# A change to a kernel

A Trainium2 kernel in raw Bass. Each change is traced through the code before it is run; then its result is given, and at the end why.

## The inputs

From the reference program:

~~~python
D_MODEL = 1024
BATCH = 1
SEQ = 256
DEPTH = 1
HEAD_DIM = 64
FOX_HEADS = 8
SWA_HEADS = 8
SWA_KV_HEADS = 2
SWA_GROUP = SWA_HEADS // SWA_KV_HEADS
WINDOW = 128
Q_BLOCK = 128
ROPE_THETA = 10000.0
N_GROUPS = 8
EXPERTS_PER_GROUP = 8
N_EXPERTS = N_GROUPS * EXPERTS_PER_GROUP
TOP_K = 2
D_EXPERT = D_MODEL // 2
MOE_BLOCK = 128
EPS = 1e-6
FOX_W = FOX_HEADS * HEAD_DIM
SWA_W = SWA_HEADS * HEAD_DIM
SWA_KV_W = SWA_KV_HEADS * HEAD_DIM
IN_SPLITS = (FOX_W, FOX_W, FOX_W, FOX_HEADS, SWA_W, SWA_KV_W, SWA_KV_W, D_MODEL, D_MODEL)
N_IN = sum(IN_SPLITS)
SPLIT_POINTS = tuple(int(v) for v in np.cumsum(IN_SPLITS)[:-1])
DEPTH_2 = 2
N_MIXERS = 2
N_MIX_HEADS = 12
W_MIX = N_MIX_HEADS * HEAD_DIM
N_MEM_HEADS = 4
W_MEM = N_MEM_HEADS * HEAD_DIM
N_MEM = 256
GMLP_CHUNK = 128
MOBA_BLOCK = 256
MOBA_TOPK = 3
MOBA_Q_BLOCK = 64
D_FF = int(math.ceil(8 * D_MODEL / 3 / 256) * 256)
ALPHA = (2.0 * DEPTH_2) ** 0.25
BETA = (8.0 * DEPTH_2) ** -0.25
LN_EPS = 1e-5
def setup_inputs(seed=0):
    out = dict(first_inputs(seed))
    for name, value in second_inputs(seed + 1).items():
        if name != "x":
            out[name + "_2"] = value
    return out
def setup_inputs(seed=0):
    import zlib
    import numpy as np
    out = dict(_drawn_inputs(seed))
    spreads = {}
    factors = {'b_gate': 4.441,
     'attn_sinks': 3.377,
     'b_group': 3.717,
     'b_expert': 4.104,
     'a_ln_v_g_2': 94.012,
     'a_ln_v_b_2': 94.418,
     'a_b_s_2': 9.187,
     'mem_2': 2.851,
     'w_mem_kv_2': 2.765}
    for name, (base, spread) in spreads.items():
        noise = np.random.default_rng([zlib.crc32(name.encode()), seed]).standard_normal(out[name].shape)
        drawn = base * np.exp(spread * noise) if base else spread * noise
        out[name] = __import__('jax').numpy.asarray(drawn.astype(out[name].dtype))
    for name, factor in factors.items():
        out[name] = (out[name] * factor).astype(out[name].dtype)
    return out
~~~

## The kernel

This version passes the check below. Parts that the changes do not touch are left out, as marked.

~~~python
import math
import numpy as np
import concourse.bass as bass
from concourse import mybir
F32 = mybir.dt.float32
F32R = mybir.dt.float32r
I32 = mybir.dt.int32
U32 = mybir.dt.uint32
ALU = mybir.AluOpType
ACT = mybir.ActivationFunctionType
X = mybir.AxisListType.X
P = 128
D = 1024
S = 256
KT = D // P
# ... lines 16 to 20 left out
EARLY = 44352
# ... lines 22 to 36 left out
class Signal:
# ... lines 38 to 40 left out
        self.at = {}
    def up(self, *points, by=1):
        self.n += by
        for point in points:
            self.at[point] = self.n
        return self.sem, by
    def of(self, point):
        return self.sem, self.at[point] if Signal.counted else self.at.get(point, 0)
    def now(self):
        return self.sem, self.n
    counted = False
class Blank:
    def then_inc(self, *a):
        return self
# ... lines 55 to 57 left out
class Lane:
# ... lines 59 to 61 left out
    def wait_ge(self, sem, value):
        if value > self.seen.get(sem.name, 0):
            self.seen[sem.name] = value
            if self.eng is not None:
                self.eng.wait_ge(sem, value)
# ... lines 67 to 100 left out
class Memory:
# ... lines 102 to 109 left out
        self.base = (self.nc.sbuf_base + 31) // 32 * 32
        self.sb("arena", ARENA)
        self.top = 0
    def region(self, name, n, at=None, dt=F32):
        if name not in self.views:
            if at is not None:
                self.top = at
            o = self.top
            self.top += n
            assert self.top <= ARENA, (name, self.top)
            self.views[name] = self.nc.alloc_sbuf_tensor_at(name, [P, n], dt, offset=self.base + 4 * o)[:, :]
        return self.views[name]
# ... lines 122 to 128 left out
class Bank:
    def __init__(self, t, was):
        self.t, self.was = t, was
class Psum:
# ... lines 133 to 136 left out
    def take(self, key, signal, point, hold=False):
        i = self.free.pop(0)
        was = self.emptied[i]
        self.emptied[i] = (signal, point)
        if not hold:
            self.free.append(i)
        self.where[key] = i
        return Bank(self.tensors[i], was[0].of(was[1]) if was else (signal.sem, 0))
# ... lines 145 to 150 left out
    def of(self, key):
        return self.tensors[self.where[key]]
# ... lines 153 to 158 left out
def cols(w, at, n=S):
# ... lines 160 to 164 left out
class Weights:
# ... lines 166 to 170 left out
        self.at = 0
# ... lines 172 to 193 left out
    def get(self, pe, view=None):
        i = self.at
        self.at += 1
        if i >= self.split:
            pe.wait_ge(*self.s_lo.of(i))
        view = view or self.chunks[i][0]
        return view(self.hi_[i % NB]), view(self.lo_[i % NB]), i
class Stream:
# ... lines 202 to 218 left out
    def lower_first(self, dve, half, signal):
        k = slice(half * (KT * S // 2), (half + 1) * (KT * S // 2))
# ... lines 221 to 230 left out
    def get(self, pe, lower=None):
        i = self.at
        self.at += 1
        pe.wait_ge(*(lower or self.s_lo).of(i))
        view = self.chunks[i][0]
        return view(self.hi[i % NH]), view(self.lo[i % NRAW]), i
# ... lines 237 to 245 left out
class Put:
    def __init__(self, first, dst, after=()):
        self.first, self.dst, self.after = first, dst, after
    def at(self, h0, nh, qt):
        return (slice(None), slice(self.first + h0 // 2, self.first + (h0 + nh) // 2), slice(qt * P, (qt + 1) * P))
def pair(t):
    return [w.rearrange("p (c s) -> p c s", s=S) for w in t]
def rows64(i):
    return slice(64 * i, 64 * i + 64)
def by_parity(n):
    return [list(range(0, n, 2)), list(range(1, n, 2))]
def memory_map(nc):
# ... lines 258 to 269 left out
    region = m.region
# ... lines 271 to 275 left out
    big_at = [EARLY, 0, m.free] + [i * SLOT for i in range(1, NS - 2)]
    assert EARLY + SLOT <= late
    m.big = [region(f"big{i}", SLOT, at) for i, at in enumerate(big_at)]
# ... lines 279 to 284 left out
    at = m.top
    m.oT = [region(f"oT{i}", KT * S, at - 2 * KT * S if i == 0 else None, F32R) for i in range(2)]
    at = m.top
# ... lines 288 to 295 left out
    at = m.top
# ... lines 297 to 301 left out
    m.vrow_a, m.vrow = region("vrow_a", P), region("vrow", P)
    assert m.top <= EARLY
    m.xn = region("xn", 2 * D, at)
    m.xn3 = m.xn.rearrange("p (t d) -> p t d", t=2)
    m.rot, m.ck = m.wsT[:, 0:2 * 640], m.kvmem[:, :]
    m.ckv = m.ck.rearrange("p (h s) -> p h s", h=8)
    m.xr = region("xr", 2 * D, free_m)
    m.memT = region("memT", KT * S)
    m.sel = [region(f"sel{i}", S) for i in range(2)]
    m.gsel = [region(f"gsel{i}", S) for i in range(2)]
    m.gselT = [region(f"gselT{i}", S) for i in range(2)]
    m.h2T = region("h2T", 2 * D)
    m.h2T4 = m.h2T.rearrange("p (t c s) -> p t c s", t=2, c=KT)
    m.xT_e = [region(f"xe{i}", KT * P, m.top - 2 * D if i == 0 else None) for i in range(2)]
    m.junk = region("junk", D)
    m.sil, m.gp, m.gT = region("sil", 512, m.top - D), region("gp", 512), region("gT", 512)
    m.yy = region("yy", 2 * D)
    m.ys = [m.yy[:, i * D:(i + 1) * D] for i in range(2)]
    m.lg = region("lg", 2 * 72)
    m.zb = region("zb", 2 * D)
    m.rr = region("rr", 1280)
    assert m.top <= EARLY
    m.z3 = m.zb.rearrange("p (t d) -> p t d", t=2)
    half = KT * S
    m.raw_b_at = [SLOT + i * half for i in range(NRAW - 1)] + [m.free]
    m.raw_b = [region(f"raw_b{i}", half, at) for i, at in enumerate(m.raw_b_at)]
# ... lines 328 to 334 stand in the diff
    m.osb_b = [region(f"o_b{i}", 512) for i in range(2)]
    m.qmT = region("qmT", 2 * S)
    assert m.top <= m.free
    side = free_m + 4 * D
    m.uT = region("uT", 6 * S, side)
    m.gb = [region(f"gb{i}", D) for i in range(2)]
    m.lvg, m.lvb = region("lvg", WM, side + 6 * S), region("lvb", WM, side + 6 * S + D)
    mix = side + 6 * S + 2 * D
    m.vg, m.vh = region("vg", 2 * WM, mix), region("vh", 2 * WM)
    m.g_fin = m.zb[:, 0:D]
# ... lines 345 to 350 stand in the diff
    return m
class Signals:
    def __init__(self, nc):
        self.nc, self.by_name, self.round_end = nc, {}, None
        self.ring_a = [Signal(nc, f"s_a_ring{i}") for i in range(NR)]
        self.ring_m = [Signal(nc, f"s_m_ring{i}") for i in range(NS + 1)]
        self.ring_b = [Signal(nc, f"s_b_ring{i}") for i in range(NRAW)]
    def __getitem__(self, name):
        if name not in self.by_name:
            self.by_name[name] = Signal(self.nc, f"s_{name}")
        return self.by_name[name]
    def in_round(self):
        return [s for n, s in self.by_name.items() if n[0:2] in ("m_", "r_")] + self.ring_m
    def restart(self):
        for s in [*self.by_name.values(), *self.ring_a, *self.ring_m, *self.ring_b]:
            s.n = 0
class Attention:
    def __init__(self, s, tag, buf, jobs, base, n_out, hold=0):
        self.jobs, self.base, self.hold = jobs, base, hold
        self.p, self.pt, self.o = buf
        self.units = [(job, hs) for job in jobs for hs in job.units]
        self.out_at = {}
        for job in jobs:
            for k in range(len(job.groups)):
                self.out_at[job.name, k] = n_out + len(self.out_at)
        self.end, self.n_out = base + len(self.units), n_out + len(self.out_at)
# ... lines 377 to 390 left out
def pe_attend(pe, ps, a, ident, fill):
    for step in [*a.steps(), len(a.units) + 4]:
        if step % 2 == 0 and step < len(a.units):
            two = a.units[step:step + 2]
            bs = [ps.take(("score", a.base + step + i), *((a.s_exps if job.mask is None else a.s_masked), a.base + step + i))
                  for i, (job, _) in enumerate(two)]
# ... lines 397 to 401 left out
            for i in range(len(two[0][1])):
                parts = [job.score(hs[i], job.qt, w) for _, hs in two]
                for k in range(len(parts[0])):
                    for b, part in zip(bs, parts):
                        pe.wait_ge(*b.was)
                        last = pe.matmul(b.t[:, i * w:(i + 1) * w], part[k][0], part[k][1],
                                         start=(k == 0), stop=(k == len(part) - 1))
            last.then_inc(*a.s_score.up(a.base + step))
        for go in fill.get(step, ()):
            go()
        if 0 <= step - 2 < len(a.units):
# ... lines 413 to 415 left out
            b = ps.take(("p", a.base + u), a.s_p_out, a.base + u)
            pe.wait_ge(*b.was)
# ... lines 418 to 421 left out
        for job, k in a.ripe(step):
            h0, nh = job.groups[k]
            n = a.out_at[job.name, k]
            b = ps.take(("o turned", n), a.s_o_lo, n)
            pe.wait_ge(*b.was)
# ... lines 427 to 430 left out
        if 0 <= step - 3 < len(a.units):
# ... lines 432 to 434 left out
            for i, h in enumerate(hs):
                k = h // PER_BANK
                n = a.out_at[job.name, k]
                if ("o", n) not in job.opened:
                    job.opened[("o", n)] = ps.take(("o", n), a.s_o_out, n, hold=True)
                    pe.wait_ge(*job.opened[("o", n)].was)
# ... lines 441 to 449 left out
def act_attend(act, ps, a, fill):
    for step in [*a.steps(), len(a.units) + 4]:
        if step % 2 == 0 and step < len(a.units):
            for u in range(step, min(step + 2, len(a.units))):
# ... lines 454 to 462 left out
                for i, h in enumerate(hs):
# ... lines 464 to 469 left out
        for go in fill.get(step, ()):
            go()
        for job, k in a.ripe(step):
            h0, nh = job.groups[k]
            n = a.out_at[job.name, k]
            h3, _ = pair(job.put.dst)
# ... lines 476 to 478 left out
def dve_attend(dve, ps, a, fill):
    for step in [*a.steps(), len(a.units) + 4]:
        if step % 2 == 0 and step < len(a.units):
            for u in range(step, min(step + 2, len(a.units))):
# ... lines 483 to 486 left out
                pick = slice(hs[0], hs[-1] + 1, hs[1] - hs[0])
                nm = job.nm[:, pick]
                dve.wait_ge(*a.s_score.of(a.base + u // 2 * 2))
                if job.mask is None:
                    dve.tensor_reduce(nm, s3, X, ALU.max, negate=True).then_inc(*a.s_masked.up(("max", a.base + u)))
                    dve.wait_ge(*a.s_masked.now())
                    dve.tensor_scalar(nm, nm, SCALE, None, ALU.mult).then_inc(*a.s_peak.up(a.base + u))
                else:
                    if u >= 4:
                        dve.wait_ge(*a.s_p_turned.of(a.base + u - 4))
                    dve.scalar_tensor_tensor(p3, s3, SCALE, job.mask.unsqueeze(1).broadcast_to([P, nh, w]), ALU.mult,
                                             ALU.add).then_inc(*a.s_masked.up(a.base + u))
                    dve.wait_ge(*a.s_masked.now())
                    if job.sinks is None:
                        dve.tensor_reduce(nm, p3, X, ALU.max, negate=True).then_inc(*a.s_peak.up(a.base + u))
                    else:
                        dve.tensor_reduce(nm, p3, X, ALU.max, negate=True).then_inc(*a.s_masked.up(("max", a.base + u)))
# ... lines 504 to 506 left out
                        if a.last(u):
                            dve.wait_ge(*a.s_peak.now())
                            dve.tensor_tensor(job.rc, job.sinks[:, 0:job.heads], job.nm, ALU.add).then_inc(
                                *a.s_sink.up(a.base + u))
        for go in fill.get(step, ()):
# ... lines 512 to 520 left out
        for job, k in a.ripe(step):
            h0, nh = job.groups[k]
            n = a.out_at[job.name, k]
            h3, l3 = pair(job.put.dst)
# ... lines 525 to 530 left out
        if 0 <= step - 3 < len(a.units) and a.last(step - 3):
# ... lines 532 to 535 left out
            if job.sinks is not None:
                dve.tensor_tensor(job.sm, job.sm, rc, ALU.add).then_inc(*a.s_masked.up(("sum", a.base + u)))
# ... lines 538 to 541 left out
            for k, (h0, nh) in enumerate(job.groups):
# ... lines 543 to 549 left out
class Program:
# ... lines 551 to 559 left out
        self.ps = Psum(m.banks)
# ... lines 561 to 593 left out
    def sp_first(self):
# ... lines 595 to 610 left out
        for dst, src in ((m.wr3[:, :, 0:8], T["w_group"][0].rearrange("(p c) n -> p c n", c=KT)),
# ... lines 612 to 615 left out
            sp.dma_start(dst, src).then_inc(*s["router"].up("all", by=16))
# ... lines 617 to 675 left out
        for w, n, base in ((m.iota32, 32, -FAR), (m.iota64, 64, 0)):
# ... lines 677 to 695 left out
    def across(self, w, src, name, evicted, ready):
        pe = self.pe
        wh, wl, i = w.get(pe)
        sh, sl = pair(src)
        b = self.ps.take(name, evicted, name)
        pe.wait_ge(*b.was)
        for c in range(KT):
            pe.wait_ge(*ready[0].of((ready[1], c // 2)))
            for j in range(2):
                n = slice(j * P, (j + 1) * P)
                last = pe.mm3(b.t[:, j * S:(j + 1) * S], wh[:, c, n], wl[:, c, n], sh[:, c, :], sl[:, c, :],
                              c + j == 0, c + j == KT)
        last.then_inc(*w.s_used.up(i, name))
    def down(self, w, src, name, evicted, ready):
        pe = self.pe
        wh, wl, i = w.get(pe)
        sh, sl = pair(src)
        b = self.ps.take(name, evicted, name)
        pe.wait_ge(*b.was)
        for c in range(KT):
            pe.wait_ge(*ready[0].of((ready[1], c // 2)))
            for t in range(2):
                at = slice(t * P, (t + 1) * P)
                last = pe.mm3(b.t[:, t * S:(t + 1) * S], sh[:, c, at], sl[:, c, at], wh[:, c, :], wl[:, c, :],
                              c + t == 0, c + t == KT)
        last.then_inc(*w.s_used.up(i, name))
    def onto(self, w, banks, src, name, emptied, ready, c0, begin, end, tag=None, between=None):
        pe = self.pe
        wh, wl, i = w.get(pe)
# ... lines 725 to 727 left out
        for c, t, h in order:
            if len(banks) < 4:
                banks.append(self.ps.take((name, len(banks)), emptied, (name, len(banks)), hold=True))
                pe.wait_ge(*banks[-1].was)
            for signal, point in ready(c):
                pe.wait_ge(*signal.of(point))
            n, half = slice(t * P, (t + 1) * P), slice(h * 512, (h + 1) * 512)
            last = pe.mm3(banks[2 * t + h].t[:, :], sh[:, c0 + c, n], sl[:, c0 + c, n], wh[:, c, half], wl[:, c, half],
# ... lines 736 to 743 left out
    def pe_first(self):
        pe, ps, m, s, w = self.pe, self.ps, self.m, self.s, self.w_a
        b = ps.take("an", s["vec"], "attn")
# ... lines 747 to 749 left out
        bs = [ps.take(("xn", c), s["hT"], ("w", c // 2)) for c in range(0, KT, 2)]
        for t in range(2):
            pe.wait_ge(*s["xn"].of(t))
            for c in range(0, KT, 2):
                b3 = bs[c // 2].t[:, :].rearrange("p (c s) -> p c s", c=2)
# ... lines 755 to 760 left out
        for n in ("q0", "q1"):
            self.across(w, m.hT, n, s["evicted"], hT)
        b = ps.take("vec", s["vec"], "all")
        pe.wait_ge(*b.was)
        pe.wait_ge(*s["vrow"].of("all"))
        pe.transpose(b.t[:, 0:88], m.vrow[0:88, :], m.ident[0:88, 0:88]).then_inc(*s["vec_turned"].up("all"))
        for n in ("k0", "k1"):
            self.across(w, m.hT, n, s["evicted"], hT)
        for n in ("v0", "v1"):
            self.down(w, m.hT, n, s["evicted"], hT)
        wh, wl, i = w.get(pe)
        sh, sl = pair(m.hT)
        for t in range(2):
            b = ps.take(("pf", t), s["evicted"], ("pf", t))
            pe.wait_ge(*b.was)
            for c in range(KT):
                at = slice(t * P, (t + 1) * P)
                last = pe.mm3(b.t[:, 0:264], sh[:, c, at], sl[:, c, at], wh[:, c, :], wl[:, c, :], c == 0, c == KT - 1)
# ... lines 779 to 781 left out
        def gate(i):
            return lambda: self.across(w, m.hT, ("gate", i), s["evicted"], hT)
        gate(0)()
        b = ps.take("forget", s["forget"], "all")
        pe.wait_ge(*b.was)
# ... lines 787 to 796 left out
        def turn_rotated():
            for t in range(2):
                b = ps.take(("rot", t), s["rot_out"], t)
                pe.wait_ge(*b.was)
# ... lines 801 to 804 left out
            b = ps.take(("rot", "k"), s["rot_out"], "k")
            pe.wait_ge(*b.was)
# ... lines 807 to 810 left out
        def onward(k, i):
            wh, wl, chunk = w.get(pe, by_four)
            pe.wait_ge(*s["o_lo"].of(("swa1" if k else "fox1", 0)))
            for j in range(0, 4, 2):
                b = ps.take(("on", k, i, j), s["gated"], ("read", k, i, j))
                pe.wait_ge(*b.was)
                for h in range(2):
                    n = slice((j + h) * P, (j + h + 1) * P)
                    for c in range(4):
                        last = pe.mm3(b.t[:, h * S:(h + 1) * S], wh[:, c, n], wl[:, c, n], oh3[:, 4 * k + c, :],
# ... lines 821 to 829 left out
        def turn_x(t):
            pe.wait_ge(*s["x_attended"].of(("x1", 2 * t + 1)))
            xk = m.x3[:, t, :].rearrange("p (n k) -> p k n", k=8)
            for h in range(2):
                b = ps.take(("h2", t, h), self.copied(t, h), (t, h))
                pe.wait_ge(*b.was)
# ... lines 836 to 838 left out
        def logits(t, h):
            if h == 0:
                b = ps.take(("logits", t), s["route"], ("lg", t))
                pe.wait_ge(*b.was)
# ... lines 843 to 858 left out
        bs = [ps.take(("mem", c), s["memT"], c) for c in range(0, KT, 2)]
        for t in range(2):
            pe.wait_ge(*s["mem"].of("all"))
            for c in range(0, KT, 2):
                pe.wait_ge(*bs[c // 2].was)
                b3 = bs[c // 2].t[:, :].rearrange("p (c s) -> p c s", c=2)
# ... lines 865 to 871 left out
        b = ps.take("count", s["route"], "pos")
        pe.wait_ge(*b.was)
# ... lines 874 to 878 left out
        b = ps.take("most", s["rounds"], "max")
        pe.wait_ge(*b.was)
# ... lines 881 to 887 left out
    def pe_gather(self, q, k0, s_gathered, s_xe):
        pe, ps, m = self.pe, self.ps, self.m
        xr4 = m.xr.rearrange("p (t k n) -> p t k n", t=2, k=8)
        s3 = m.sel[q % 2].rearrange("p (t n) -> p t n", t=2)
        b = ps.take(("xe", q, k0), s_xe, (q, k0))
        pe.wait_ge(*b.was)
# ... lines 894 to 898 left out
    def pe_turn_g(self, q):
        pe, ps, m, s = self.pe, self.ps, self.m, self.s
        g3 = m.gsel[q % 2].rearrange("p (t n) -> p t n", t=2)
        b = ps.take(("gselT", q), s["m_gselT"], q)
        pe.wait_ge(*b.was)
# ... lines 904 to 910 left out
    def act_first(self):
        act, ps, m, s, w = self.act, self.ps, self.m, self.s, self.w_a
# ... lines 913 to 927 left out
        def evict(name, dst, src):
            act.wait_ge(*s["used"].of(name))
            act.copy(dst, src).then_inc(*s["evicted"].up(name))
        at = [0]
# ... lines 932 to 984 left out
        def sigmoids():
            act.wait_ge(*s["evicted"].now())
            for i in range(2):
                at_ = slice(i * 8 * S, (i + 1) * 8 * S)
# ... lines 989 to 992 left out
        for i in range(2):
            split()
            for j in (0, 2):
                at_ = slice((4 * i + j) * S, (4 * i + j + 2) * S)
# ... lines 997 to 1029 left out
    def dve_split(self, dst, gain, off, tmp, turned, s_hi, s_w, name, midway=None):
# ... lines 1031 to 1037 left out
        for c in range(0, KT, 2):
# ... lines 1039 to 1041 left out
            for i in range(2):
                of = 0.0 if off is None else m.vec[:, off + c + i:off + c + i + 1]
                last = dve.tensor_scalar(w[:, i * S:(i + 1) * S], src[:, i * S:(i + 1) * S],
                                         m.vec[:, gain + c + i:gain + c + i + 1], of, ALU.mult, ALU.add)
# ... lines 1046 to 1048 left out
            h, l = (z[:, c * S:(c + 2) * S] for z in dst)
# ... lines 1050 to 1053 left out
    def dve_first(self):
        dve, ps, m, s, w = self.dve, self.ps, self.m, self.s, self.w_a
# ... lines 1056 to 1068 left out
        at = [0]
# ... lines 1070 to 1081 left out
        dve.tensor_tensor(z.rearrange("p (t h) -> p t h", t=2), self.pj3[:, :, 0:8],
                          self.bfb.unsqueeze(1).broadcast_to([P, 2, 8]), ALU.add).then_inc(*s["lf"].up("z"))
# ... lines 1084 to 1086 left out
        dve.tensor_scalar(az, az, 1.0, None, ALU.add).then_inc(*s["lf"].up("plus"))
# ... lines 1088 to 1100 left out
        dve.tensor_scalar(rn, ang, 1.0 / (2 * math.pi), rnd_, ALU.mult, ALU.add).then_inc(*rope.up("turns"))
        dve.wait_ge(*rope.now())
        dve.tensor_scalar(rn, rn, -rnd_, None, ALU.add).then_inc(*rope.up("whole"))
        c1v, c2v = 6.28125, 0.001934051513671875
        for cv in (c1v, c2v, 2 * math.pi - c1v - c2v):
            dve.wait_ge(*rope.now())
            dve.scalar_tensor_tensor(ang, rn, -cv, ang, ALU.mult, ALU.add).then_inc(*rope.up(("rest", cv)))
# ... lines 1108 to 1111 left out
        dve.tensor_scalar(ang, ang, math.pi / 2, None, ALU.add).then_inc(*rope.up("quarter"))
# ... lines 1113 to 1115 left out
        dve.tensor_tensor(ang, ang, rn, ALU.add).then_inc(*rope.up("under"))
# ... lines 1117 to 1130 left out
        for t in range(2):
# ... lines 1132 to 1141 left out
            for at_, i, j, op in ((0, 0, 1, ALU.subtract), (32, 2, 3, ALU.add)):
# ... lines 1143 to 1150 left out
        def fox_part(i):
            split()
            dve.wait_ge(*s["sigmoid"].of(1))
            for j in (0, 2):
                at_ = slice((4 * i + j) * S, (4 * i + j + 2) * S)
# ... lines 1156 to 1164 left out
        for i in range(2):
            split()
            for j in (0, 2):
                at_ = slice((4 * i + j) * S, (4 * i + j + 2) * S)
# ... lines 1169 to 1174 left out
                dve.tensor_tensor(gs, gs, m.gates[:, at_], ALU.add).then_inc(*s["gated"].up(("sum", i, j)))
# ... lines 1176 to 1183 left out
        def add(t, h):
            xs = m.x3[:, t, h * 512:(h + 1) * 512]
            dve.wait_ge(*s["used"].of(("x1", 2 * t + h)))
            dve.tensor_tensor(xs, ps.of(("x1", 2 * t + h))[:, :], xs, ALU.add).then_inc(
                *s["x_attended"].up(("x1", 2 * t + h)))
        lg3 = m.lg.rearrange("p (t n) -> p t n", t=2)
        def biased(t):
            dve.wait_ge(*s["logits"].of(t))
            dve.scalar_tensor_tensor(lg3[:, t, :], ps.of(("logits", t))[:, 0:72], r[t], m.brt, ALU.mult,
                                     ALU.add).then_inc(*s["route"].up(("lg", t)))
        add(0, 0)
        add(0, 1)
        add(1, 0)
        self.dve_mean("h", 0)
        self.copy_x(dve.tensor_copy, 0, 1)
        add(1, 1)
# ... lines 1200 to 1206 left out
    def dve_mean(self, tag, t):
        dve, m, s = self.dve, self.m, self.s
        dve.wait_ge(*s["rms_act"].of(("sum", tag, t)))
        dve.tensor_scalar(m.tiny(f"r1_{tag}{t}"), m.tiny(f"ss_{tag}{t}"), 1.0 / D, EPS, ALU.mult, ALU.add).then_inc(
# ... lines 1211 to 1268 left out
    def load_m(self, sp, i):
# ... lines 1270 to 1273 left out
        else:
            for j in range(2):
                n = slice(j * SLOT // 2, (j + 1) * SLOT // 2)
# ... lines 1277 to 1293 left out
    def dve_route(self):
        dve, ps, m, s, v = self.dve, self.ps, self.m, self.s, self.route
# ... lines 1296 to 1320 left out
        dve.tensor_reduce(v["es"], v["tmp"].rearrange("p (a g) -> p a g", g=8), X, ALU.add).then_inc(*route.up("es"))
# ... lines 1322 to 1332 left out
        dve.scalar_tensor_tensor(v["eid3"], v["gif"].unsqueeze(2).broadcast_to([P, 2, 2]), 8.0, v["tif3"], ALU.mult,
                                 ALU.add).then_inc(*route.up("eid"))
# ... lines 1335 to 1340 left out
        dve.tensor_tensor(v["A3"], pick4[:, :, 0, :], pick4[:, :, 1, :], ALU.add).then_inc(*route.up("A"))
# ... lines 1342 to 1346 left out
        dve.scalar_tensor_tensor(v["pos"], ps.of("count")[:, 0:128], -float(FAR), v["Am"], ALU.add, ALU.mult).then_inc(
# ... lines 1348 to 1354 left out
        dve.tensor_reduce(mxc, ps.of("most")[:, 0:64], X, ALU.max).then_inc(*done.up("max"))
# ... lines 1356 to 1358 left out
        dve.tensor_reduce(rfl, cap8, X, ALU.add).then_inc(*done.up("sum"))
# ... lines 1360 to 1362 left out
        dve.tensor_reduce(v["se"], v["eg"], X, ALU.add).then_inc(*route.up("se"))
        own()
        dve.wait_ge(*s["route_act"].of("e2"))
        dve.scalar_tensor_tensor(v["gt3"][:, :, 0], v["e2"], 1.0, v["se"], ALU.add, ALU.mult).then_inc(*route.up("sum"))
# ... lines 1367 to 1374 left out
        dve.tensor_tensor(v["G3"], ga4[:, :, 0, :], ga4[:, :, 1, :], ALU.add).then_inc(*route.up("G"))
# ... lines 1376 to 1380 left out
        at = 4 * (q % NQ)
# ... lines 1382 to 1389 left out
        at = 4 * (q % NQ)
# ... lines 1391 to 1397 left out
        dve, ps, m = self.dve, self.ps, self.m
# ... lines 1399 to 1412 left out
    def pe_round(self):
        pe, ps, m, s = self.pe, self.ps, self.m, self.s
# ... lines 1415 to 1417 left out
        def combine(q):
# ... lines 1419 to 1421 left out
            for t in range(2):
                for h in range(2):
                    b = ps.take(("combine", q, t, h), s["m_x"], (q, t, h))
                    pe.wait_ge(*b.was)
                    pe.matmul(b.t[:, :], m.gselT[n][:, t * P:(t + 1) * P], m.ys[n][:, h * 512:(h + 1) * 512],
                              start=True, stop=True).then_inc(*s["m_combine"].up((q, t, h)))
        def memory(layer):
# ... lines 1429 to 1431 left out
            b = ps.take(("km", layer), s["m_kv_out"], ("k", layer))
            pe.wait_ge(*b.was)
# ... lines 1434 to 1438 left out
            b = ps.take(("vm", layer), s["m_kv_out"], ("v", layer))
            pe.wait_ge(*b.was)
# ... lines 1441 to 1460 left out
        for q in range(NQ):
            n = q % 2
            xe = m.xT_e[n].rearrange("p (k n) -> p k n", k=8)
            h1 = ps.take(("h1", q), s["m_silu"], q, hold=True)
            h3 = ps.take(("h3", q), s["m_gated"], q, hold=True)
            pe.wait_ge(*h1.was)
            pe.wait_ge(*h3.was)
# ... lines 1468 to 1488 left out
            b = ps.take(("hT", q), s["m_hT"], q)
            pe.wait_ge(*b.was)
# ... lines 1491 to 1496 left out
            if q == 3:
                wsr, chunk = self.get_m()
                for i in range(0, 12, 3):
                    b = ps.take(("ws", i), s["m_ws"], i)
                    pe.wait_ge(*b.was)
# ... lines 1502 to 1504 left out
            two = [ps.take(("y", q, h), s["m_y" if q + 1 < NQ else "c_y"], (q, h)) for h in range(2)]
            for b in two:
                pe.wait_ge(*b.was)
            pe.wait_ge(*s["m_hT"].of(q))
            if q + 1 < NQ:
                each, chunk = self.get_four()
                for h, b in enumerate(two):
# ... lines 1512 to 1518 left out
            for r in range(4):
                w, i = self.get_m()
                for h, b in enumerate(two):
# ... lines 1522 to 1528 left out
    def act_round(self):
        act, ps, m, s = self.act, self.ps, self.m, self.s
        act.wait_ge(*s["rounds"].of("all"))
        for q in range(NQ):
# ... lines 1533 to 1536 left out
            act.activation(m.sil, ps.of(("h1", q))[:, :], ACT.Silu).then_inc(*s["m_silu"].up(q))
# ... lines 1538 to 1555 left out
        act, ps, m, s = self.act, self.ps, self.m, self.s
# ... lines 1557 to 1561 left out
    def dve_round(self):
        dve, ps, m, s = self.dve, self.ps, self.m, self.s
        dve.wait_ge(*s["rounds"].of("all"))
        def combine(q):
            for t in range(2):
                for h in range(2):
# ... lines 1568 to 1571 left out
                    dve.tensor_tensor(xs, ps.of(("combine", q, t, h))[:, :], xs, ALU.add).then_inc(
# ... lines 1573 to 1600 left out
    def between_rounds(self):
        nc, pe, act, dve, ps, m, s, v = self.nc, self.pe, self.act, self.dve, self.ps, self.m, self.s, self.route
# ... lines 1603 to 1608 left out
        for i, (t, h) in enumerate(((0, 0), (0, 1), (1, 0), (1, 1))):
            pe.matmul(ps.tensors[others[i]][:, :], m.gselT[q % 2][:, t * P:(t + 1) * P],
                      m.ys[q % 2][:, h * 512:(h + 1) * 512], start=True, stop=True).then_inc(*s["r_combine"].up((t, h)))
        for i, (t, h) in enumerate(((0, 0), (0, 1), (1, 0), (1, 1))):
# ... lines 1613 to 1615 left out
            dve.tensor_tensor(xs, ps.tensors[others[i]][:, :], xs, ALU.add).then_inc(*s["r_x"].up((t, h)))
# ... lines 1617 to 1626 left out
        self.ps = Psum(m.banks)
        dve.tensor_scalar(v["pos"], v["pos"], -float(CAP), None, ALU.add).then_inc(*s["r_pos"].up("next"))
# ... lines 1629 to 1636 left out
    def last_plan(self):
# ... lines 1638 to 1641 left out
        for layer, (wi, order) in enumerate(((T["a_w_in_2"][0], (3, 4, 5, 6, 0, 1, 2)),
# ... lines 1643 to 1651 left out
        self.w_b = Stream(m, chunks, s.ring_b, s["hi_b"], s["lo_b"], s["used_b"])
# ... lines 1653 to 1677 left out
    def sp_last(self):
# ... lines 1679 to 1687 left out
        for dst, src in ((m.lvg, T["a_ln_v_g_2"][0]), (m.lvb, T["a_ln_v_b_2"][0])):
            sp.dma_start(dst, src.partition_broadcast(P)).then_inc(*s["lv"].up("all", by=16))
        sp.wait_ge(*s["m_sel"].of(("gsel", NQ - 1)))
        for k in range(2):
            sp.dma_start(m.bsb[64 * k:64 * k + 64, :].rearrange("p (c t) -> p c t", c=6),
                         T["a_b_s_2"][0].rearrange("(c k) t -> k c t", k=2)[k].partition_broadcast(64)).then_inc(
                             *s["bs"].up("all", by=16))
# ... lines 1695 to 1708 left out
        for j, (t, h) in enumerate(((0, 0), (0, 1), (1, 0), (1, 1))):
            n = slice(h * 512, (h + 1) * 512)
# ... lines 1711 to 1714 left out
    def pe_last(self):
        pe, ps, m, s, w = self.pe, self.ps, self.m, self.s, self.w_b
        def turn(n, t):
            for h in range(2):
                b = ps.take(("z", n, t, h), s["xT"], (n, t, h))
                pe.wait_ge(*s["x_b"].of((n, t, h)))
                pe.wait_ge(*b.was)
# ... lines 1722 to 1725 left out
        xh, xl = pair(m.xT)
        def rows_tile(b, wh, wl, n, t, midway=None):
            at = slice(t * P, (t + 1) * P)
            for c in range(KT):
                if midway and c == KT // 2:
                    midway()
                pe.wait_ge(*s["xT"].of((n, t, c // 4)))
                last = pe.mm3(b[:, t * S:(t + 1) * S], xh[:, c, at], xl[:, c, at], wh[:, c, :], wl[:, c, :],
                              c == 0, c == KT - 1)
            return last
        def lead(n, three):
            got = []
            for k, (name, evicted) in enumerate(three):
                wh, wl, i = w.get(pe, s["lo_first"] if n + k == 0 else None)
                b = ps.take(name, evicted, name, hold=True)
                pe.wait_ge(*b.was)
                rows_tile(b.t, wh, wl, n, 0, (lambda: turn(n, 1)) if k == 2 else
                          (lambda: pe.wait_ge(*w.s_lo.of(0))) if n + k == 0 else None)
                got.append((name, b.t, wh, wl, i))
            for name, b, wh, wl, i in got:
                rows_tile(b, wh, wl, n, 1).then_inc(*s["used_b"].up(i, name))
                ps.let(name)
        def by_rows_(name, evicted, n):
            wh, wl, i = w.get(pe)
            b = ps.take(name, evicted, name)
            pe.wait_ge(*b.was)
            rows_tile(b.t, wh, wl, n, 0)
            rows_tile(b.t, wh, wl, n, 1).then_inc(*s["used_b"].up(i, name))
        def across(name, evicted, n):
            wh, wl, i = w.get(pe)
            b = ps.take(name, evicted, name)
            pe.wait_ge(*b.was)
            pe.wait_ge(*s["xT"].of((n, 1, 1)))
            for c in range(KT):
                for j in range(2):
# ... lines 1761 to 1766 stand in the diff
            order = [(c, h) for h in range(2) for c in range(2)] if end else [(c, h) for c in range(2) for h in range(2)]
            at = slice(t * P, (t + 1) * P)
            for c, h in order:
                k = 2 * t + h
                if k not in banks:
                    b = ps.take((name, k), s["z"], (name, k), hold=True)
                    pe.wait_ge(*b.was)
                    banks[k] = b.t[:, :]
                for signal, point in ready(c0 + c, t):
                    pe.wait_ge(*signal.of(point))
                half = slice(h * 512, (h + 1) * 512)
                last = pe.mm3(banks[k], sh[:, c0 + c, at], sl[:, c0 + c, at], wh[:, c, half], wl[:, c, half],
                              begin and c == 0, end and c == 1)
                if end and c == 1:
                    ps.let((name, k))
                    if h == 0:
                        last.then_inc(*s["used_b"].up((name, k)))
            return last
        def onto(banks, src, name, c0, begin, ready):
            wh, wl, i = w.get(pe)
            onto_tile((wh, wl), banks, src, name, c0, 0, begin, False, ready)
            onto_tile((wh, wl), banks, src, name, c0, 1, begin, False, ready).then_inc(*s["used_b"].up(i))
        def tail(n, banks, name, parts):
            got = []
            def first():
                src, c0, ready = parts[len(got)]
                wh, wl, i = w.get(pe)
                end = len(got) == len(parts) - 1
                last = onto_tile((wh, wl), banks, src, name, c0, 0, False, end, ready)
                if end:
                    last.then_inc(*s["used_b"].up((name, 1)))
                got.append(((wh, wl), i))
            def rest():
                while len(got) < len(parts):
                    first()
                for k, (src, c0, ready) in enumerate(parts):
                    wl_, i = got[k]
                    end = k == len(parts) - 1
                    onto_tile(wl_, banks, src, name, c0, 1, False, end, ready).then_inc(
                        *s["used_b"].up(i, *([(name, 3)] if end else [])))
                    if k == 1 and n < 4:
                        turn(n, 0)
            return first, rest
        def turn_f(layer, i):
            b = ps.take(("ft", layer, i), s["f_lo"], (layer, i))
            pe.wait_ge(*b.was)
            pe.wait_ge(*s["f"].of(("u", layer, i)))
            for j in range(2):
                for t in range(2):
                    last = pe.transpose(b.t[:, j * S + t * P:j * S + (t + 1) * P],
                                        m.sg[i][:, t * S + j * P:t * S + (j + 1) * P], m.ident[:, :])
            last.then_inc(*s["f_turned"].up((layer, i)))
        def ffn(layer):
            n, name, banks = 2 * layer + 1, ("ffn", layer), {}
            lead(n, [(("g", layer, 0), s["silu"]), (("u", layer, 0), s["f"]), (("g", layer, 1), s["silu"])])
            by_rows_(("u", layer, 1), s["f"], n)
            def part(i):
# ... lines 1824 to 1833 stand in the diff
            tail(n + 1, banks, name, [part(i) for i in range(self.n_f - 3, self.n_f)])[1]()
        q = NQ - 1
        for t in range(2):
            for h in range(2):
                b = ps.take(("c", t, h), s["c_x"], (t, h))
                pe.wait_ge(*b.was)
                pe.wait_ge(*s["c_y"].of((q, h)))
                pe.wait_ge(*s["m_gselT"].of(q))
                pe.matmul(b.t[:, :], m.gselT[q % 2][:, t * P:(t + 1) * P], m.ys[q % 2][:, h * 512:(h + 1) * 512],
                          start=True, stop=True).then_inc(*s["c_out"].up((t, h)))
        turn(0, 0)
        ev = s["evicted_b"]
        lead(0, [(("v", 0, i), s["gelu"]) for i in range(3)])
        across(("qm", 0), ev, 0)
        across(("uT", 0), ev, 0)
        def spatial():
            for i in range(0, 12, 4):
                b = ps.take(("sp", i), s["mixed"], ("read", i), hold=True)
                pe.wait_ge(*b.was)
                b4 = b.t[:, :].rearrange("p (c t s) -> p c t s", c=2, t=2)
                for t in range(2):
                    pe.wait_ge(*s["vh"].of(t))
                    for c in range(2):
                        for k in range(2):
                            h = i + 2 * c + k
                            last = pe.matmul(b4[64 * k:64 * k + 64, c, t, :], self.vh3[:, t, h * 64:h * 64 + 64],
                                             m.wsT[:, h * P:(h + 1) * P], start=True, stop=True)
                last.then_inc(*s["spatial"].up(i))
        fill = {0: [lambda: across(("uT", 1), ev, 0)], 2: [lambda: across(("uT", 2), ev, 0)], 3: [spatial]}
# ... lines 1863 to 1870 left out
        across(("qm", 1), ev, 2)
        banks1 = {}
        def outs(c, t):
            return [(s["o_lo_b"], (f"moba{c // 2}{t}" if c < 6 else f"mem1{t}", 0))]
        fill = {4 * i + 2 * k: [lambda i=i, name=name: across((name, 1, i), ev, 2)]
                for i in range(3) for k, name in enumerate("qk")}
        first, rest = tail(3, banks1, ("mix", 1), [(cat, c0, outs) for c0 in (0, 2, 4)])
        fill.update({13: [lambda: onto(banks1, cat, ("mix", 1), 6, True, outs)], 16: [first], 19: [first]})
        pe_attend(pe, ps, self.moba, m.ident, fill)
        rest()
        ffn(1)
    def act_last(self):
        act, ps, m, s, w = self.act, self.ps, self.m, self.s, self.w_b
        at = [0]
        def split(n=NH):
            w.upper(act, at[0] + n)
            at[0] += 1
        def split_x(n, t, halves=(0, 1)):
            for h in halves:
                act.wait_ge(*s["z_turned"].of((n, t, h)))
                act.copy(pair(m.xT)[0][:, 4 * h:4 * h + 4, t * P:(t + 1) * P],
                         ps.of(("z", n, t, h))[:, :].rearrange("p (c s) -> p c s", c=4)).then_inc(
                             *s["xT_hi"].up((n, t, h)))
        def evict(name, dst, tiles=False):
            src = ps.of(name)[:, :]
# ... lines 1896 to 1904 stand in the diff
                act.wait_ge(*s["f_turned"].of((layer, i)))
                act.copy(m.fT[i][0], ps.of(("ft", layer, i))[:, :]).then_inc(*s["f_hi"].up((layer, i)))
                return
            act.wait_ge(*s["f"].of(("u", layer, i)))
            act.copy(m.fT[i % 3][0], m.sg[i % 2]).then_inc(*s["f_hi"].up((layer, i)))
        def ffn(layer):
            for i in range(2):
                split()
                silu(layer, i)
                split()
            upper_f(layer, 0)
            for i in range(2, self.n_f):
                split()
                if i == 2:
                    upper_f(layer, 1)
                silu(layer, i)
                split()
                upper_f(layer, i)
                if i < self.n_f - 1:
                    split()
            self.act_warm(ACT.Sqrt)
        def root(n, t):
            r1 = m.tiny(f"r1_{n}{t}")
            act.wait_ge(*s["stat"].of((n, t, "var")))
            act.activation(r1, r1, ACT.Sqrt).then_inc(*s["root"].up((n, t)))
# ... lines 1930 to 1965 left out
        for i in range(3):
            split()
            act.wait_ge(*s["used_b"].of(("v", 0, i)))
# ... lines 1969 to 1977 left out
        def gelu_u():
            for i in range(3):
                at_ = slice(2 * i * S, (2 * i + 2) * S)
# ... lines 1981 to 1984 left out
        for i in range(0, 12, 4):
            at_ = slice((i // 2) * S, (i // 2 + 2) * S)
# ... lines 1987 to 1993 left out
        def heads(name, i):
            dst = {"q": m.qb, "k": m.kb}
            split()
            evict((name, 1, i), dst[name][:, 2 * i * S:(2 * i + 2) * S])
# ... lines 1998 to 2002 left out
        fill = {4 * i + 2 * k: [lambda i=i, name=name: heads(name, i)] for i in range(3) for k, name in enumerate("qk")}
# ... lines 2004 to 2009 left out
    def dve_last(self):
        dve, ps, m, s, w = self.dve, self.ps, self.m, self.s, self.w_b
        at = [0]
# ... lines 2013 to 2015 left out
        def lower_x(n, t, halves=(0, 1)):
            for h in halves:
                blocks = slice(4 * h, 4 * h + 4), slice(t * P, (t + 1) * P)
                xh, xl = pair(m.xT)
                dve.wait_ge(*s["xT_hi"].of((n, t, h)))
                dve.tensor_tensor(xl[:, blocks[0], blocks[1]],
                                  ps.of(("z", n, t, h))[:, :].rearrange("p (c s) -> p c s", c=4),
                                  xh[:, blocks[0], blocks[1]].bitcast(F32), ALU.subtract).then_inc(
                                      *s["xT"].up((n, t, h)))
        def normed(n, t, name):
            stat = s["stat"]
            st, ag, r1, r2 = (m.tiny(f"{k}_{n}{t}", c) for k, c in (("st", 12), ("ag", 2), ("r1", 1), ("r2", 1)))
            for h in range(2):
                zs, xs = m.z3[:, t, h * 512:(h + 1) * 512], m.x3[:, t, h * 512:(h + 1) * 512]
                dve.wait_ge(*s["used_b"].of((name, 2 * t + h)))
                dve.wait_ge(*s["x_b"].of((n - 1, t, h)))
                dve.scalar_tensor_tensor(zs, xs, ALPHA, ps.of((name, 2 * t + h))[:, :], ALU.mult, ALU.add).then_inc(
                    *s["z"].up((name, 2 * t + h)))
                dve.wait_ge(*s["z"].now())
                dve.bn_stats(st[:, 6 * h:6 * h + 6], zs).then_inc(*stat.up((n, t, h)))
            dve.wait_ge(*stat.now())
            dve.bn_aggr(ag, st).then_inc(*stat.up((n, t, "mean")))
            dve.wait_ge(*stat.now())
            dve.tensor_scalar(r1, ag[:, 1:2], LN_EPS, None, ALU.add).then_inc(*stat.up((n, t, "var")))
            dve.wait_ge(*s["root"].of((n, t)))
            dve.reciprocal(r2, r1).then_inc(*stat.up((n, t, "scale")))
            dve.wait_ge(*stat.now())
            dve.wait_ge(*s["gain"].of(n))
            dve.wait_ge(*s["bias"].of(n))
            for h in range(2):
                k = slice(h * 512, (h + 1) * 512)
                dve.scalar_tensor_tensor(m.z3[:, t, k], m.z3[:, t, k], ag[:, 0:1], m.gb[0][:, k], ALU.subtract,
                                         ALU.mult).then_inc(*stat.up((n, t, h, "gain")))
# ... lines 2049 to 2054 stand in the diff
            dve.tensor_tensor(m.sg[i % 2], m.sg[i % 2], ps.of(("u", layer, i))[:, :], ALU.mult).then_inc(
                *s["f"].up(("u", layer, i)))
        def lower_f(layer, i):
            src = ps.of(("ft", layer, i))[:, :] if i < 2 else m.sg[i % 2]
            dve.wait_ge(*s["f_hi"].of((layer, i)))
            dve.tensor_tensor(m.fT[i % 3][1], src, m.fT[i % 3][0].bitcast(F32), ALU.subtract).then_inc(
                *s["f_lo"].up((layer, i)))
        def ffn(layer):
            for i in range(2):
                split()
                split()
                times(layer, i)
            lower_f(layer, 0)
            for i in range(2, self.n_f):
# ... lines 2069 to 2076 stand in the diff
        def norm(n, name):
            if n != 3:
                split()
            normed(n, 0, name)
            split()
            lower_x(n, 0)
            normed(n, 1, name)
            lower_x(n, 1)
            split()
        own = s["rms_last"]
        def sum_up(t, h):
            xs = m.x3[:, t, h * 512:(h + 1) * 512]
            dve.wait_ge(*s["c_out"].of((t, h)))
            dve.wait_ge(*s["m_x"].of((NQ - 2, t, h)))
            dve.tensor_tensor(xs, ps.of(("c", t, h))[:, :], xs, ALU.add).then_inc(*s["c_x"].up((t, h)))
        def mean_x(t):
            ss = m.tiny(f"ss_z{t}", 2)
            dve.wait_ge(*s["c_ss"].of((t, 1)))
            dve.scalar_tensor_tensor(m.tiny(f"r1_z{t}"), ss[:, 0:1], EPS * D, ss[:, 1:2], ALU.add, ALU.add).then_inc(
                *own.up(("sum", t)))
        def scale_x(t):
            r1, r2 = m.tiny(f"r1_z{t}"), m.tiny(f"r2_z{t}")
            dve.wait_ge(*s["root"].of((0, t)))
            dve.reciprocal(r2, r1).then_inc(*own.up(("scale", t)))
            dve.wait_ge(*own.now())
            dve.wait_ge(*s["g_fin"].of("in"))
# ... lines 2103 to 2121 left out
        def normed_v(t):
# ... lines 2123 to 2130 left out
            dve.tensor_scalar(r1, ag[:, 1:2], LN_EPS, None, ALU.add).then_inc(*own.up(("var", t)))
# ... lines 2132 to 2138 left out
            dve.scalar_tensor_tensor(self.vh3[:, t, :], self.vh3[:, t, :], r2, m.lvb, ALU.mult, ALU.add).then_inc(
# ... lines 2140 to 2148 left out
        dve.wait_ge(*s["bs"].of("all"))
        dve.wait_ge(*s["vh"].now())
        for i in range(0, 12, 4):
            b4 = ps.of(("sp", i))[:, :].rearrange("p (c t s) -> p c t s", c=2, t=2)
            at_ = slice((i // 2) * S, (i // 2 + 2) * S)
# ... lines 2154 to 2156 left out
            for c in range(2):
                last = dve.tensor_tensor(v[:, c * S:(c + 1) * S].rearrange("p (t s) -> p t s", t=2), b4[:, c],
                                         bias[:, c:c + 1, :].broadcast_to([P, 2, P]), ALU.add)
# ... lines 2160 to 2249 left out
~~~

## The check

Each version is built for the chip and then run in the instruction-level simulator with its race detector on. The run must end, and the outputs must be finite and agree with the reference within bounds. A version can fail by a data race, a semaphore race, a deadlock, NaN or inf, wrong values, a read of memory that it has not written, or a refusal by the build. The simulator fills memory that was never written with NaN and refuses most reads of bytes that still belong to an earlier tile.

## Change 1, to the kernel above

~~~diff
--- before.py
+++ after.py
@@ -328,7 +328,8 @@
     m.lo_b = [region(f"lo_b{i}", half, at, F32R) for i, at in enumerate(m.raw_b_at)]
     hi_at = [free_m + 2 * D, free_m, m.free + half, 0, half]
     m.hi_b = [region(f"hi_b{i}", half, at, F32R) for i, at in enumerate(hi_at)]
-    m.xT = [region(f"xT{i}", half, EARLY if i == 0 else None, F32R) for i in range(2)]
+    m.xT_both = region("xT", 2 * half, EARLY, F32R)
+    m.xT = [m.xT_both[:, i * half:(i + 1) * half] for i in range(2)]
     m.catT = [region(f"cat{i}", half, 4 * SLOT if i == 0 else None, F32R) for i in range(2)]
     m.pb_b = [region(f"p_b{i}", 512) for i in range(4)]
     m.ptb_b = [region(f"pt_b{i}", 512) for i in range(2)]
@@ -345,6 +346,7 @@
     m.bsb = region("bsb", 6 * P, side + 7312 + 2 * D)
     assert m.top <= EARLY
     m.sg = [region(f"sg{i}", 2 * S, side if i == 0 else None) for i in range(2)]
+    m.fs = region("fs", 2 * S)
     m.fT = [[region(f"f{i}{j}", 2 * S, mix if i + j == 0 else None, F32R) for j in range(2)] for i in range(3)]
     m.qb = region("qb", 6 * S, side)
     m.kb, m.vb = region("kb", 6 * S, mix), region("vb", 2 * WM)
@@ -1761,6 +1763,19 @@
                     k, at = slice(j * P, (j + 1) * P), slice(j * S, (j + 1) * S)
                     last = pe.mm3(b.t[:, at], wh[:, c, k], wl[:, c, k], xh[:, c, :], xl[:, c, :], c + j == 0, c + j == KT)
             last.then_inc(*s["used_b"].up(i, name))
+        x_both = m.xT_both.rearrange("p (z c s) -> p c z s", z=2, c=KT)
+        def across_wide(name, part, n):
+            wh, wl, i = w.get(pe)
+            bs = [ps.take((*name, j), s["part"], (*part, j)) for j in range(2)]
+            pe.wait_ge(*s["xT"].of((n, 1, 1)))
+            for j, b in enumerate(bs):
+                k = slice(j * P, (j + 1) * P)
+                pe.wait_ge(*b.was)
+                for c in range(KT):
+                    pe.matmul(b.t[:, :].rearrange("p (z s) -> p z s", z=2), wh[:, c, k], x_both[:, c], start=(c == 0),
+                              stop=False)
+                    last = pe.matmul(b.t[:, S:2 * S], wl[:, c, k], xh[:, c, :], start=False, stop=(c == KT - 1))
+                last.then_inc(*(s["used_b"].up(i, (*name, j)) if j else s["used_b"].up((*name, j))))
         def onto_tile(wl_, banks, src, name, c0, t, begin, end, ready):
             wh, wl = wl_
             sh, sl = src
@@ -1824,10 +1839,10 @@
                 return pair(m.fT[i % 3]), 0, lambda c, t: [(s["f_lo"], (layer, i))]
             turn_f(layer, 0)
             for i in range(2, self.n_f):
-                across(("g", layer, i), s["silu"], n)
+                across_wide(("g", layer, i), ("g", layer, i), n)
                 if i == 2:
                     turn_f(layer, 1)
-                across(("u", layer, i), s["f"], n)
+                across_wide(("u", layer, i), ("u", layer, i), n)
                 if i < self.n_f - 1:
                     src, _, ready = part(i - 2)
                     onto(banks, src, name, 0, i == 2, ready)
@@ -1896,9 +1911,11 @@
             act.wait_ge(*s["used_b"].of(name))
             act.copy(dst, src.rearrange("p (t n) -> p t n", t=2) if tiles else src).then_inc(*s["evicted_b"].up(name))
         def silu(layer, i):
+            if i >= 2:
+                act.wait_ge(*s["part"].of(("g", layer, i, 1)))
+                act.activation(m.sg[i % 2], m.sg[i % 2], ACT.Silu).then_inc(*s["silu"].up(("g", layer, i)))
+                return
             act.wait_ge(*s["used_b"].of(("g", layer, i)))
-            if i >= 2:
-                act.wait_ge(*s["f_lo"].of((layer, i - 2)))
             act.activation(m.sg[i % 2], ps.of(("g", layer, i))[:, :], ACT.Silu).then_inc(*s["silu"].up(("g", layer, i)))
         def upper_f(layer, i):
             if i < 2:
@@ -2049,6 +2066,18 @@
                 dve.wait_ge(*stat.now())
                 dve.scalar_tensor_tensor(m.x3[:, t, k], m.z3[:, t, k], r2, m.gb[1][:, k], ALU.mult,
                                          ALU.add).then_inc(*s["x_b"].up((n, t, h)))
+        def part(name, layer, i, dst):
+            for j in range(2):
+                b = ps.of((name, layer, i, j))
+                at = slice(j * S, (j + 1) * S)
+                dve.wait_ge(*s["used_b"].of((name, layer, i, j)))
+                dve.tensor_reduce(dst[:, at], b[:, :].rearrange("p (z s) -> p s z", z=2), X, ALU.add).then_inc(
+                    *s["part"].up((name, layer, i, j)))
+        def times_wide(layer, i):
+            part("u", layer, i, m.fs)
+            dve.wait_ge(*s["part"].now())
+            dve.wait_ge(*s["silu"].of(("g", layer, i)))
+            dve.tensor_tensor(m.sg[i % 2], m.sg[i % 2], m.fs, ALU.mult).then_inc(*s["f"].up(("u", layer, i)))
         def times(layer, i):
             dve.wait_ge(*s["used_b"].of(("u", layer, i)))
             dve.wait_ge(*s["silu"].of(("g", layer, i)))
@@ -2069,8 +2098,10 @@
                 split()
                 if i == 2:
                     lower_f(layer, 1)
+                dve.wait_ge(*s["f_lo"].of((layer, i - 2)))
+                part("g", layer, i, m.sg[i % 2])
                 split()
-                times(layer, i)
+                times_wide(layer, i)
                 lower_f(layer, i)
                 if i < self.n_f - 1:
                     split()
~~~

### Trace

1. The hunks in order.
- Memory map: `xT0`, `xT1` become one F32R tensor `xT` of `2 * half` at `EARLY`; `m.xT` are its two halves.
- New F32 region `fs`, 512 words, after `sg1`.
- PE `across_wide`: two banks per chunk, keys `(g|u, layer, i, j)`, emptied by new signal `part`; `used_b` rises twice per chunk.
- PE `ffn`: chunks i ≥ 2 use `across_wide`.
- ACT `silu`: for i ≥ 2 in place on `sg[i % 2]`, waits on `part`; the `f_lo` wait is dropped.
- DVE `part`, `times_wide`: reduce a bank into `sg` or `fs`, then multiply.
- DVE `ffn`: `f_lo` wait, `part("g")`, `times_wide`.

2. Layout. `half` = 8·256 = 2048. `xT` covers words 44352 to 48448, the same as the two old regions, and `catT` starts at its own `4 * SLOT`. With `side` as origin: `sg0` 0–512, `sg1` 512–1024, `fs` 1024–1536; `mix` = side + 1536 + 2048 = side + 3584, where `fT` is placed explicitly. So nothing moves. `gb[0]` starts at side + 1536, just past `fs`. `fs` lies over `uT` and `qb`, both side to side + 1536, as `sg` does.

3. Is `fs` written before it is read, and after the old owners finish? `part("u", ..., m.fs)` writes columns 0–255 and 256–511 under the name `fs`, then `dve.wait_ge(*s["part"].now())` precedes the read. The first write waits on `used_b` of `("u", layer, 2, 0)`, a matmul behind `xT` of `(n, 1, 1)`, which follows the norm of the mixer output, which follows every use of `uT` or `qb`. The later writes of `qb` in layer 1 come from `evict` behind `used_b` matmuls that need the norm after `ffn(0)`, itself behind the last `f_lo`. Reuse between trips: `times_wide(i)` reads `fs`, raises `f`; ACT `upper_f` waits for it; `lower_f(i)` waits on `f_hi`; only then comes `part("u", i + 1)`. Ordered.

4. Arithmetic. `x_both[:, c]` has shape [128, z=2, s=256], z step 2048, hi at z = 0 and lo at z = 1; both later steps stay inside the 4096-word row. Output 512 fp32 columns, which is one bank, the limit in the Trainium skill, "PSUM — Partial Sum Buffer". For c = 0 the wide matmul has `start=True` and writes all 512 columns: wh·xh left, wh·xl right. The second adds wl·xh on columns 256–511, whose bits are set. For c = 1..7 both add. Summing over z gives wh·xh + wh·xl + wl·xh for feature block j over 256 tokens, stored at `dst[:, j*S:(j+1)*S]`, the layout that `across` produced. The body of `mm3` is left out; three products match its four operands' hi/lo split. Only one `start=True` per bank occurs, so no bits are cleared midway. Both operands are F32R views.

5. `stop`. The last wide matmul has `stop=False`, so columns 0–255 never get a stop flag, while the final narrow matmul does. The same PSUM page states that the last flag has no effect on hardware. Whether the builder checks it per column is not printed; no finding rests on it.

6. The reduce. `tensor_reduce(dst, src, X, ALU.add)` on DVE: input [128, 256, 2] fp32 in PSUM, steps 1 and 256, inside one bank; output [128, 256] fp32 SBUF. One PSUM input, legal for VectorE. It waits on `used_b (name, layer, i, j)`, attached to the last matmul of bank j; the Trainium skill, "TensorE: Matmul & The Clock Gate", states matmuls complete in program order, so the bank is whole. Keys agree: `(*name, j)` = `("g", layer, i, j)`. The weight point `i` is raised only at j = 1, after the last use of `wh`, `wl`.

7. Writes to `sg[i % 2]`. i = 2: `sg0` was read by the transposes of `turn_f(0)` and earlier by `times(0)`. DVE waits on `f_lo (layer, 0)`, behind `f_hi`, behind `f_turned`. Closed. i = 3: `f_lo (layer, 1)` likewise covers `turn_f(1)`. i = 4 to 10 (`D_FF` = 2816, 11 chunks of 256): `f_lo (i − 2)` is the DVE read of `sg` in `lower_f`, which waited on ACT's read. ACT Silu waits on `part (g, i, 1)`; the count includes j = 0, raised by the same FIFO engine. `times_wide` waits on `silu`; `upper_f` waits on `f`. The dropped ACT wait is implied through `part`.

8. Bank rotation. Free list A..H, 8 banks, entering `ffn`. `lead` holds and returns A, B, C: D E F G H A B C. u1 = D, ft0 = E, g2 = F, G, ft1 = H, u2 = A, B. `onto(0)` holds C, D, E, F (waits: silu g1, f u1, f_lo 0, part g2,0), leaving G H A B. g3 = G, H (part g2,1; f_lo 1), u3 = A, B (part u2). From there g always takes G, H and waits on part g(i−1), u takes A, B and waits on part u(i−1). Every new bank has one reader, DVE, and `pe.wait_ge(*b.was)` precedes its first matmul. The body of `let` is left out; with another order each wait still names an earlier point.

9. Deadlock at i = 2? DVE order: split, `lower_f(1)`, part g2. `lower_f(1)` needs ACT `upper_f(1)`, needing PE `turn_f(1)`, issued after g2. g2's banks were last used before the lead and are emptied by earlier DVE work, so PE reaches `turn_f(1)`; it waits on `f (u, 1)`, raised before. ACT: `upper_f(1)` precedes `silu(2)`, which waits for part g2, after `lower_f(1)`. No cycle.

10. Splits. Their order and number are unchanged on both engines. A split that frees a hi slot depends on `used_b` of an earlier chunk; could that chunk wait on a `part` that DVE issues after the split? PE g(i) waits on part g(i−1), issued in DVE trip i−1; u(i) waits on part u(i−1), also trip i−1. ACT `silu(i)` formerly waited on PE g(i); now also on DVE's first split of trip i and part g(i). That DVE split needs ACT's upper of a matching split; both engines count splits in step in the printed `ffn` loops, and ACT's first split of trip i precedes `silu(i)`. The look-ahead of DVE `split` is left out. DVE part g(i) needs chunk g(i) lowered by a split before it; previously the second split of trip i stood ahead of `times(i)`, and any look-ahead of one chunk or more has g(i) done by the first.

11. Tail. i = 10 has no `onto`; `tail` uses `fT` parts 8, 9, 10 behind `f_lo`. `turn(n, 0)` takes G, H, waiting on part g10, already issued. The rewrite of `xT` by `split_x` follows `z_turned`, a later PE instruction than all wide matmuls.

12. Weighing. No fault was followed to a failure. The riskiest new access is DVE's reduce into `sg[i % 2]`, closed by `dve.wait_ge(*s["f_lo"].of((layer, i - 2)))`; next is `fs` over `uT`/`qb`, closed in step 3. Residual risk lies in the unseen split look-ahead and the stop flag. The forecast is a pass.

Verdict before the run: it passes the check (chance of passing: 80 in 100).

### Result

The version passed the check. It also gave the right result on a Trainium2 chip.

## Why change 1 passed

A near version read memory that it had not written, or went out of bounds:

~~~text
RuntimeError: Attempt to read data for sbuf tensor xT_both_137 (id: 111) accessed memory that's potentially conflicting with
  - xT0_135 (line 120, 
~~~

From that version to this one:

~~~diff
--- before.py
+++ after.py
@@ -329,6 +329,6 @@
     hi_at = [free_m + 2 * D, free_m, m.free + half, 0, half]
     m.hi_b = [region(f"hi_b{i}", half, at, F32R) for i, at in enumerate(hi_at)]
-    m.xT = [region(f"xT{i}", half, EARLY if i == 0 else None, F32R) for i in range(2)]
-    m.xT_both = m.nc.alloc_sbuf_tensor_at("xT_both", [P, 2 * half], F32R, offset=m.base + 4 * EARLY)[:, :]
+    m.xT_both = region("xT", 2 * half, EARLY, F32R)
+    m.xT = [m.xT_both[:, i * half:(i + 1) * half] for i in range(2)]
     m.catT = [region(f"cat{i}", half, 4 * SLOT if i == 0 else None, F32R) for i in range(2)]
     m.pb_b = [region(f"p_b{i}", 512) for i in range(4)]
~~~

The place most exposed is the new read of `x_both[:, c]` in `across_wide`: one matmul operand spans the hi half and the lo half, 2048 words apart. It holds because `m.xT_both = region("xT", 2 * half, EARLY, F32R)` is the only tensor on words 44352 to 48448 in this phase, and `m.xT` are slices of it. `split_x` writes the hi half through `pair(m.xT)[0]` and `lower_x` writes the lo half through `xl`, both under the name that the matmul reads. `pe.wait_ge(*s["xT"].of((n, 1, 1)))` orders the read behind them.

The deciding rule comes from the check and the message: the simulator refuses most reads of bytes that belong to another tile. The near version kept `xT0` and `xT1` as tensors of their own and laid `xT_both` over them with `alloc_sbuf_tensor_at` at the same offset. The writes went to `xT0` and `xT1`, nothing wrote `xT_both`, and the message names that pair: a read of `xT_both_137` conflicting with `xT0_135`. The reader is likely the first wide matmul. The addresses and waits were the same, so that alias would likely have read the right bytes on a chip (not run).

The other risks close on `dve.wait_ge(*s["f_lo"].of((layer, i - 2)))` for `sg` and `pe.wait_ge(*b.was)` for the banks.

The trace in hindsight. Steps 4, 6 and 7 decided it. Step 8 is false in its letters: it left out `turn(n, 1)`, which `lead` calls while A, B and C are held and which takes D and E. With `let` appending, as step 8 assumes, the list after `lead` is F G H D E A B C. So g2 takes H and D, `onto(0)` holds C, F, G, H, and from i = 3 on g takes D, E. The points waited on from `onto(0)` on are the ones that step 8 named, so its conclusion stands. Step 9's "last used before the lead" is then false for D, which `lower_x` on DVE empties, and the G, H of step 11 are D, E. Step 2 compared only the addresses of `xT` and never asked under which name `split_x` and `lower_x` write it, the point where the near version failed. Step 3 named `uT` and `qb` under `fs` but missed `gselT`, at side + 1024 to 1536, last read at the start of `pe_last`.

Left-out lines carried step 4 (`mm3`), step 7 (`n_f` = 11), step 8 (`let`, the free list), step 9 ("emptied by earlier DVE work") and step 10 (DVE `split`). The result settles the stop flag and the split look-ahead: the build accepted it, the run ended, and the chip gave right values.

To carry over. When a change adds a wider view over buffers placed at fixed offsets, check that the writers and the new reader reach the bytes through one allocated tensor; most reads of a second allocation at the same offset that has not been written under its own name are refused by the simulator.
